# A change to a kernel

A Trainium2 kernel in raw Bass. Each change is traced through the code before it is run; then its result is given, and at the end why.

## The inputs

From the reference program:

~~~python
D_MODEL = 1024
BATCH = 1
SEQ = 2048
DEPTH = 1
CHUNK = 64
N_META = 16
HEAD_DIM = 64
A_HEADS = 8
A_KV_HEADS = 2
A_WINDOW = 128
A_WINDOW_CHUNKS = A_WINDOW // CHUNK
B_HEADS = 8
B_KV_RANK = 128
IDX_HEADS = 8
IDX_DIM = 64
TOPK_MAX = 256
B_Q_BLOCK = 64
D_FF = -(-8 * D_MODEL // (3 * 256)) * 256
DEEPNORM_ALPHA = (2 * DEPTH) ** 0.25
DEEPNORM_BETA = (8 * DEPTH) ** -0.25
A_Q = A_HEADS * HEAD_DIM
A_KV = A_KV_HEADS * HEAD_DIM
B_Q = B_HEADS * HEAD_DIM
IN_COLS = (A_Q, A_KV, A_KV, B_Q, B_KV_RANK, IDX_HEADS * IDX_DIM, IDX_DIM, IDX_HEADS, 2 * D_MODEL)
IN_WIDTH = sum(IN_COLS)
kernel_name = "hybrid_swa_sink_dsa_gated_deepnorm"
_drawn_inputs = setup_inputs
def setup_inputs(seed: int = 0) -> dict:
    key = jax.random.key(seed)
    ks = jax.random.split(key, 24)
    def nrm(k, shape, scale):
        return jax.random.normal(k, shape, jnp.float32) * scale
    beta = DEEPNORM_BETA
    return {
        "x": nrm(ks[0], (BATCH, SEQ, D_MODEL), 1.0),
        "meta_tokens": nrm(ks[1], (N_META, D_MODEL), 1.0),
        "ln0_g": 1.0 + nrm(ks[2], (D_MODEL,), 0.02),
        "ln0_b": nrm(ks[3], (D_MODEL,), 0.02),
        "w_in": nrm(ks[4], (DEPTH, D_MODEL, IN_WIDTH), D_MODEL ** -0.5),
        "b_gate": nrm(ks[5], (DEPTH, 2 * D_MODEL), 0.02),
        "kv_norm_g": 1.0 + nrm(ks[6], (DEPTH, B_KV_RANK), 0.02),
        "w_uk": nrm(ks[7], (DEPTH, B_HEADS, B_KV_RANK, HEAD_DIM), B_KV_RANK ** -0.5),
        "w_uv": nrm(ks[8], (DEPTH, B_HEADS, B_KV_RANK, HEAD_DIM), B_KV_RANK ** -0.5),
        "k_idx_g": 1.0 + nrm(ks[9], (DEPTH, IDX_DIM), 0.02),
        "k_idx_b": nrm(ks[10], (DEPTH, IDX_DIM), 0.02),
        "sinks": nrm(ks[11], (DEPTH, A_HEADS), 0.5),
        "w_o_a": nrm(ks[12], (DEPTH, A_Q, D_MODEL), A_Q ** -0.5 * beta),
        "w_o_b": nrm(ks[13], (DEPTH, B_Q, D_MODEL), B_Q ** -0.5 * beta),
        "w_out": nrm(ks[14], (DEPTH, D_MODEL, D_MODEL), D_MODEL ** -0.5 * beta),
        "ln1_g": 1.0 + nrm(ks[15], (DEPTH, D_MODEL), 0.02),
        "ln1_b": nrm(ks[16], (DEPTH, D_MODEL), 0.02),
        "w_ff_gate": nrm(ks[17], (DEPTH, D_MODEL, D_FF), D_MODEL ** -0.5),
        "w_ff_up": nrm(ks[18], (DEPTH, D_MODEL, D_FF), D_MODEL ** -0.5),
        "w_ff_down": nrm(ks[19], (DEPTH, D_FF, D_MODEL), D_FF ** -0.5 * beta),
        "ln2_g": 1.0 + nrm(ks[20], (DEPTH, D_MODEL), 0.02),
        "ln2_b": nrm(ks[21], (DEPTH, D_MODEL), 0.02),
    }
def setup_inputs(seed=0):
    import zlib
    import numpy as np
    out = dict(_drawn_inputs(seed))
    spreads = {}
    factors = {'meta_tokens': 8.0,
     'b_gate': 8.0,
     'kv_norm_g': 8.0,
     'k_idx_g': 5.134,
     'k_idx_b': 6.364,
     'sinks': 8.0,
     'ln1_g': 2.748,
     'ln1_b': 2.729,
     'ln2_g': 2.953,
     'ln2_b': 2.749}
    for name, (base, spread) in spreads.items():
        noise = np.random.default_rng([zlib.crc32(name.encode()), seed]).standard_normal(out[name].shape)
        drawn = base * np.exp(spread * noise) if base else spread * noise
        out[name] = __import__('jax').numpy.asarray(drawn.astype(out[name].dtype))
    for name, factor in factors.items():
        out[name] = (out[name] * factor).astype(out[name].dtype)
    return out
~~~

## The kernel

This version passes the check below. Parts that the changes do not touch are left out, as marked.

~~~python
from contextlib import ExitStack
import concourse.bass as bass
from concourse import mybir
ALU = mybir.AluOpType
ACT = mybir.ActivationFunctionType
AX = mybir.AxisListType.X
F32 = mybir.dt.float32
F32R = mybir.dt.float32r
I32 = mybir.dt.int32
BF16 = mybir.dt.bfloat16
P = 128
D = 1024
# ... lines 13 to 15 left out
L = SEQ + META
CHUNK = 64
HEADS = 8
DH = 64
# ... lines 20 to 36 left out
TINY, TOP = 2.0 ** -126, 3e38
MANTISSA = 23
EXPONENTS = [64, 32, 16, 8, 4, 2, 1]
ROUNDS = len(EXPONENTS) + 1 + MANTISSA
# ... lines 41 to 44 left out
IDX_AHEAD = 4 * HEADS
LATE = TILES // 2 - 2
LATE_STEPS = {LATE: 37, LATE + 1: 71}
FIRST_STEP, LAST_STEP = -IDX_AHEAD - 7, max(HEADS * (2 * LATE - 2) + 10, STEPS - IDX_AHEAD + 1)
# ... lines 49 to 59 left out
    def sb(self, name, shape, dt=F32):
        return self.enter_context(self.nc.sbuf_tensor(f"{self.tag}_{name}", shape, dt))
# ... lines 62 to 72 left out
def make_identity(nc, pool, ident, ready):
    pool.memset(ident[:, :], 0.0)
    pool.drain()
    pool.affine_select(out=ident[:, :], in_=ident[:, :], compare_op=ALU.not_equal, fill=1.0, base=0,
                       pattern=[[-1, P]], channel_multiplier=1).then_inc(ready, 1)
def width(t):
    return META + P * (t + 1)
# ... lines 80 to 86 left out
def piece_steps():
# ... lines 88 to 93 left out
    steps, lead, passed, total = {}, KT * (-FIRST_STEP - IDX_AHEAD), 0, sum(columns(n) for n in range(-IDX_AHEAD, LAST_STEP + 1))
    done, many_in_all, held_at = 0, KT * len(UNITS), LAST_STEP
    for n in range(FIRST_STEP, LAST_STEP + 1):
# ... lines 97 to 105 left out
        elif n <= held_at + RELOAD_STEPS:
            many = 0
        steps[n] = range(done, done + min(many, KT))
        done = steps[n].stop
    return steps
# ... lines 111 to 121 left out
def project_and_select(nc, x, meta_tokens, ln0_g, ln0_b, w_in, b_gate, kv_norm_g, k_idx_g, k_idx_b, h0, proj, v_nat, h_kept, c_kept, dist_kept, late_score, w_uk, wuk_t):
    c_nat_kept, c_hi_kept, c_lo_kept = c_kept
    with Scope(nc, "pj") as s:
# ... lines 125 to 133 left out
        of_search = (s.sem("iota_ready"), s.sem("scale_ready"), s.sem("wi_loaded"), s.sem("wi_ready"), s.sem("widx_ready"), s.sem("qi_loaded"), s.sem("qi_hi"), s.sem("qi_lo"),
                     s.sem("idx_ready"), s.sem("rel_ready"), s.sem("rel_free"), s.sem("idx_done"), s.sems("count_ready"), s.sems("sign_ready"),
                     s.sems("cand_ready"), s.sems("kth_ready"), s.sem("fix_ready"), s.sem("fix_counted"), s.sem("dist_ready"), s.sem("dist_stored"))
# ... lines 137 to 365 left out
        with Scope(nc, "se") as a:
            w_hi, w_lo = [first_hi, a.sb("w_hi", [P, KT, P], F32R)], [first_lo, a.sb("w_lo", [P, KT, P], F32R)]
            row = [a.sb(f"row{v}", [P, GROUP]) for v in range(3)]
            bias_rows = a.sb("bias_rows", [SPLIT_CHUNKS, P])
            ki_hi = a.sb("ki_hi", [P, L], F32R)
            kg, bias, stats, mean_var = a.sb("kg", [P, DH]), a.sb("bias", [P, SPLIT_CHUNKS]), a.sb("stats", [P, 6]), a.sb("mv", [P, 2])
            square, var_eps = a.sb("square", [P, 1]), a.sb("ve", [P, 2])
            ki_lo = a.sb("ki_lo", [P, L], F32R)
            kb, rstd, neg_scale, undo = a.sb("kb", [P, DH]), a.sb("rstd", [P, 2]), a.sb("neg_scale", [P, HEADS // 2]), a.sb("undo", [P, 2])
            count, wanted, sign = a.sb("count", [P, 2]), a.sb("wanted", [P, 2]), a.sb("sign", [P, 2])
            cg = a.sb("cg", [P, P])
            cin, kin, vin = a.sb("cin", [P, P]), a.sb("kin", [DH, P]), a.sb("vin", [P, P])
            cn, kn, vn = [a.sb(f"cn{u}", [P, P]) for u in range(2)], [a.sb(f"kn{u}", [P, 2, DH]) for u in range(2)], a.sb("vn", [P, P])
            ch, cl = [a.sb(f"ch{u}", [P, P], F32R) for u in range(2)], [a.sb(f"cl{u}", [P, P], F32R) for u in range(2)]
            qi = a.sb("qi", [P, HEADS, P])
            qi_2 = [a.sb(f"qi_2{u}", [P, HEADS, P], F32R) for u in range(2)]
            w_idx = a.sb("w_idx", [P, TILES, HEADS])
            query_key = a.sb("query_key", [P, L])
            dist = a.sb("dist", [P, L])
            score = late_score
            ints = score[1][:, 0, :].bitcast(I32)
            rel = [a.sb(f"rel{u}", [P, WIDEST]) for u in range(RELS)]
            greater, equal = a.sb("greater", [P, L], BF16), a.sb("equal", [P, L], BF16)
# ... lines 389 to 395 stand in the diff
            powers, steps = a.sb("powers", [P, MANTISSA]), a.sb("steps", [P, 2, MANTISSA])
            eights = a.sb("eights", [P, 3, 8])
            half = a.sb("half", [P, 2])
            acc = [a.ps(f"acc{u}", [P, GROUP]) for u in range(2)]
            nat, back = a.ps("nat", [P, 512]), a.ps("back", [P, 512])
            big_i = [a.ps(f"big_i{u}", [P, 1024]) for u in range(2)]
            (w_loaded, hi_ready, lo_ready, acc_ready, acc_copied, stored, h_loaded, g_loaded, key_loaded, nat_ready, square_ready, var_ready,
             rstd_ready, norm_ready, back_ready, key_hi, key_lo, v_stored, n_stored, c_stored) = of_units
            (iota_ready, scale_ready, wi_loaded, wi_ready, widx_ready, qi_loaded, qi_hi, qi_lo, idx_ready, rel_ready, rel_free, idx_done, count_ready,
             sign_ready, cand_ready, kth_ready, fix_ready, fix_counted, dist_ready, dist_stored) = of_search
            KEY_TILES = [(j, min(P, L - j)) for j in range(0, L, P)]
            NK = len(KEY_TILES)
            def cuts(t):
                many = 1 if width(t) < 400 else max(2, len(blocks(t)))
                size = -(-width(t) // many // META) * META
                return [(a, min(size, width(t) - a)) for a in range(0, width(t), size)]
            idx_at = {item: i for i, item in enumerate((m, b) for m in range(STEPS) for b in range(len(cuts(m // HEADS))))}
            def index_blocks(m):
                return len(cuts(m // HEADS)) if 0 <= m < STEPS else 0
            def search_a(n, half):
                q, at = divmod(n + HEADS, 2 * HEADS)
# ... lines 417 to 423 left out
            def score_of(t):
                return score[t // 2 % 2][:, t % 2, 0:width(t)]
            def one(tile, c):
                return tile[:, c:c + 1]
# ... lines 428 to 433 left out
            with nc.Block() as block:
# ... lines 435 to 518 left out
                def _(pool):
                    pool.iota(ints, pattern=[[-1, L]], base=META, channel_multiplier=1).then_inc(iota_ready, 1)
                    pool.memset(half[:, :], -0.5)
                    for e in range(MANTISSA):
                        pool.memset(one(powers, e), 2.0 ** -(e + 1))
                    pool.drain()
                    def low_part(k, quarters=range(4)):
                        for e in quarters:
                            if e == 0:
                                pool.wait_ge(hi_ready, k + 1)
                            of = slice(2 * e, 2 * e + 2)
                            last = pool.tensor_tensor(w_lo[k % 2][:, of, :], raw[k % 2][:, of, :], f32(w_hi[k % 2][:, of, :]), ALU.subtract)
                            if e == 3:
                                last.then_inc(lo_ready, 1)
                    def low_parts(n, quarters):
                        for u in units_in(n):
                            k = UNITS[u][2]
                            if u == LAST_OF_LOAD[k] and k + 2 < len(LOADS):
                                low_part(k + 2, quarters)
                    def inverse_root(j):
                        rows = KEY_TILES[j][1]
                        pool.wait_ge(var_ready, j + 1)
                        pool.tensor_tensor(rstd[0:rows, :], var_eps[0:rows, :], half[0:rows, :], ALU.pow).then_inc(rstd_ready, 1)
                    def low_index(t):
                        pool.drain()
                        pool.wait_ge(qi_hi, t + 1)
                        pool.tensor_tensor(qi_2[t % 2][DH:P, :, :], qi[DH:P, :, :], f32(qi_2[t % 2][DH:P, :, :]), ALU.subtract).then_inc(qi_lo, 1)
# ... lines 546 to 552 stand in the diff
                        pool.tensor_scalar(one(sign, c), one(sign, c), -1.0, None, ALU.add)
                        pool.drain()
                        span = 2 * TOPK - 1 - w
                        pool.tensor_scalar(one(wanted, c), one(sign, c), float(span if c else span * 0.5), 0.0 if c else (w + 1) * 0.5, ALU.mult, ALU.add)
                        pool.drain()
                        if c:
                            pool.tensor_scalar(limit[:, :], one(wanted, c), -1.0, 0.5, ALU.mult, ALU.add)
                            pool.drain()
# ... lines 561 to 567 stand in the diff
                            up, down = 2.0 ** EXPONENTS[r], 2.0 ** -EXPONENTS[r]
                            pool.tensor_scalar(one(step, c), one(count, c), one(wanted, c), up - down, ALU.is_ge, ALU.mult)
                            pool.drain()
                            pool.tensor_scalar(one(cand, c), one(step, c), down, one(cand, c), ALU.add, ALU.mult).then_inc(cand_ready[c], 1)
                        elif r == len(EXPONENTS):
                            pool.tensor_scalar(one(step, c), one(count, c), one(wanted, c), 0.5, ALU.is_ge, ALU.mult)
                            pool.drain()
                            pool.tensor_scalar(one(cand, c), one(step, c), 0.5, one(cand, c), ALU.add, ALU.mult)
                            pool.drain()
                            pool.tensor_scalar(one(cand, c), one(cand, c), -TINY if c else TINY, one(cand, c), ALU.is_le if c else ALU.is_ge, ALU.mult)
# ... lines 578 to 608 stand in the diff
                        pool.drain()
                        pool.tensor_tensor(fix_cand[:, :], one(kth, 1), steps[:, 1, MANTISSA - 1:MANTISSA], ALU.subtract).then_inc(fix_ready, 1)
                        w = width(2 * q + 1)
                        pool.tensor_scalar(one(wanted, 1), one(wanted, 1), 0.5, (w + 1) * 0.5, ALU.mult, ALU.add)
                        pool.drain()
                    def settle_second(q):
                        pool.wait_ge(fix_counted, q)
                        pool.tensor_scalar(one(step, 1), fix_count[:, :], one(wanted, 1), steps[:, 1, MANTISSA - 1:MANTISSA], ALU.is_ge, ALU.mult)
                        pool.drain()
                        pool.tensor_tensor(one(kth, 1), one(kth, 1), one(step, 1), ALU.subtract)
                        pool.drain()
                        pool.tensor_tensor(one(kth, 1), one(kth, 1), one(sign, 1), ALU.mult).then_inc(kth_ready[1], 1)
                        pool.drain()
                    def part_a(n, half):
# ... lines 623 to 632 stand in the diff
                            settle_second(n // (2 * HEADS))
                        if q and r < 0:
                            orient(q, 1)
                        elif q:
                            judge(q, 1, r)
                            if r == ROUNDS - 1:
                                settle_first(q)
                    low_part(1)
                    low_index(0)
                    for n in range(FIRST_STEP, LAST_STEP + 1):
                        m = n + IDX_AHEAD
                        for u in units_behind(n, 1):
                            if u < NK:
                                inverse_root(u)
                        part_a(n, 0)
                        low_parts(n - 2, [0])
                        part_b(n, 0)
                        low_parts(n - 2, [1])
                        part_a(n, 1)
                        low_parts(n - 2, [2])
                        part_b(n, 1)
                        low_parts(n - 2, [3])
# ... lines 655 to 729 left out
                def _(act):
# ... lines 731 to 747 left out
                    def squares(j):
# ... lines 749 to 753 left out
                        act.activation(vn[0:n, :], nat[0:n, 0:P], ACT.Square, accum_out=square[0:n, :])
# ... lines 755 to 773 left out
                    def orient(q):
# ... lines 775 to 778 left out
                        act.activation(junk_s[:, 0:width(t)], score_of(t), ACT.Sign, accum_out=one(count, 1)).then_inc(count_ready[1], 1)
                    def flip(q):
                        t = 2 * q + 1
                        act.wait_ge(sign_ready[1], q)
                        act.activation(score_of(t), score_of(t), ACT.Identity, scale=one(sign, 1))
                        act.drain()
                    def tally(q, r):
                        t, i = 2 * q + 1, r - len(EXPONENTS) - 1
                        if i <= 0:
                            act.wait_ge(cand_ready[1], (len(EXPONENTS) + 2) * (q - 1) + r + 1)
                        else:
                            act.drain()
                            act.activation(verdict[:, :], one(count, 1), ACT.Sign, bias=limit[:, :])
                            act.drain()
                            act.activation(one(cand, 1), verdict[:, :], ACT.Identity, scale=steps[:, 1, i:i + 1], bias=one(cand, 1))
                            act.drain()
                        act.activation(junk_s[:, 0:width(t)], score_of(t), ACT.Sign, bias=one(cand, 1), accum_out=one(count, 1)).then_inc(count_ready[1], 1)
                    def part_b(n, half):
# ... lines 797 to 799 left out
                        elif q:
# ... lines 801 to 812 left out
                    act.sem_inc(widx_ready, 1)
# ... lines 814 to 838 left out
                def _(dve):
                    def normalize(j):
# ... lines 841 to 849 left out
                        dve.sem_inc(var_ready, 1)
# ... lines 851 to 861 left out
                        dve.drain()
                        dve.tensor_copy(kn[j % 2][0:n, 1, :], kn[j % 2][0:n, 0, :]).then_inc(norm_ready, 1)
                    def low_keys(j):
                        first, n = KEY_TILES[j]
                        dve.wait_ge(key_hi, j + 1)
                        dve.tensor_tensor(cl[j % 2][:, 0:n], back[:, 0:n], f32(ch[j % 2][:, 0:n]), ALU.subtract)
                        dve.tensor_tensor(ki_lo[:, first:first + n], back[:, P:P + n], f32(ki_hi[:, first:first + n]), ALU.subtract).then_inc(key_lo, 1)
                    def sum_index(m, b):
                        t, h = divmod(m, HEADS)
                        i = idx_at[m, b]
                        a0, wb = cuts(t)[b]
                        out = score_of(t)[:, a0:a0 + wb]
                        dve.wait_ge(rel_ready, i + 1)
                        if h == 0:
                            dve.tensor_scalar(out, rel[i % RELS][:, 0:wb], w_idx[:, t, h:h + 1], None, ALU.mult).then_inc(rel_free, 1)
                        else:
                            dve.scalar_tensor_tensor(out=out, in0=rel[i % RELS][:, 0:wb], scalar=w_idx[:, t, h:h + 1], in1=out,
                                                     op0=ALU.mult, op1=ALU.add).then_inc(rel_free, 1)
                        dve.drain()
                    def hide(t):
                        dve.memset(score_of(t)[0:DH, width(t) - CHUNK:width(t)], -BIG)
# ... lines 883 to 900 stand in the diff
                        dve.tensor_scalar(greater[:, 0:width(t)], score_of(t), fix_cand[:, :], None, ALU.is_ge, ALU.add,
# ... lines 902 to 908 stand in the diff
                        c, w, x = t % 2, width(t), score_of(t)
                        dve.tensor_scalar(greater[:, 0:w], x, one(kth, c), None, ALU.is_gt, ALU.add, accum_out=one(above, c))
                        dve.drain()
                    def mark_equal(t):
                        c, w, x = t % 2, width(t), score_of(t)
                        dve.tensor_scalar(equal[:, 0:w], x, one(kth, c), None, ALU.is_equal)
                        dve.tensor_scalar(one(left, c), one(above, c), -1.0, float(TOPK), ALU.mult, ALU.add)
                        dve.drain()
                    def number_equal(t):
                        c, w, x = t % 2, width(t), score_of(t)
                        dve.tensor_tensor_scan(x, equal[:, 0:w], equal[:, 0:w], 0.0, ALU.add, ALU.max)
                        dve.drain()
                    def choose(t):
                        c, w, x = t % 2, width(t), score_of(t)
                        dve.scalar_tensor_tensor(out=equal[:, 0:w], in0=x, scalar=one(left, c), in1=equal[:, 0:w], op0=ALU.is_le, op1=ALU.mult)
                        dve.drain()
                    def join(t):
                        w = width(t)
                        dve.tensor_tensor(equal[:, 0:w], equal[:, 0:w], greater[:, 0:w], ALU.add)
                        dve.drain()
                    def mask(t):
# ... lines 930 to 934 left out
                    def first_pair():
                        low = dist[:, 0:width(1)]
                        dve.tensor_scalar(low, score_of(1), -1.0, None, ALU.mult)
# ... lines 938 to 943 left out
                        dve.tensor_scalar(one(kth, 1), eights[:, 2, 0:1], -1.0, None, ALU.mult)
# ... lines 945 to 971 left out
                    def distances(t):
# ... lines 973 to 981 left out
                        dve.sem_inc(dist_ready, 1)
                    def part_a(n, half):
# ... lines 984 to 986 left out
                        elif q:
# ... lines 988 to 993 left out
                    dve.sem_inc(scale_ready, 1)
# ... lines 995 to 1027 left out
def attention(nc, proj, v_nat, wuk_t, w_uv, sinks, attn, c_kept, dist_kept, score, done_with):
    c_nat_kept, c_hi_kept, c_lo_kept = c_kept
    with Scope(nc, "at") as s:
# ... lines 1031 to 1057 left out
        junk_v, junk_s = s.sb("junk_v", [P, L], BF16), s.sb("junk_s", [P, L], BF16)
        undo = s.sb("undo", [P, 4])
        count, wanted, sign = s.sb("count", [P, 2]), s.sb("wanted", [P, 2]), s.sb("sign", [P, 2])
        step, base, cand = s.sb("step", [P, 2]), s.sb("base", [P, 2]), s.sb("cand", [P, 2])
        kth, fix_count, fix_cand = s.sb("kth", [P, 4]), s.sb("fix_count", [P, 1]), s.sb("fix_cand", [P, 1])
        limit, verdict = s.sb("limit", [P, 1]), s.sb("verdict", [P, 1])
        above, left = s.sb("above", [P, 2]), s.sb("left", [P, 2])
        powers, steps = s.sb("powers", [P, MANTISSA]), s.sb("steps", [P, 2, MANTISSA])
# ... lines 1066 to 1073 left out
        count_ready, sign_ready, cand_ready, kth_ready = s.sems("count_ready"), s.sems("sign_ready"), s.sems("cand_ready"), s.sems("kth_ready")
# ... lines 1075 to 1123 left out
        def late_round(n):
            for q, first in LATE_STEPS.items():
                if first <= n <= first + ROUNDS + 2:
# ... lines 1127 to 1132 left out
        def one(tile, c):
            return tile[:, c:c + 1]
        def of_parity(tile, n):
            return tile[:, :, :].rearrange("p (j e) q -> p j e q", e=2)[:, :, n, :]
        with nc.Block() as block:
# ... lines 1138 to 1203 left out
            def _(pool):
                make_identity(nc, pool, ident, id_ready)
                pool.iota(u_b[0][:, :].bitcast(I32), pattern=[[-1, L]], base=META, channel_multiplier=1)
                for e in range(MANTISSA):
                    pool.memset(one(powers, e), 2.0 ** -(e + 1))
                pool.iota(ints[:, 0:META], pattern=[[-1, META]], base=META, channel_multiplier=1)
                pool.iota(ints[:, META:WA], pattern=[[-1, WIN]], base=CHUNK, channel_multiplier=1)
# ... lines 1211 to 1216 left out
                pool.sem_inc(iota_ready, 1)
# ... lines 1218 to 1239 left out
                def orient(q, c):
                    w = width(2 * q + c)
                    pool.wait_ge(count_ready[c], 1 + nth(q, ROUNDS + 1))
                    pool.tensor_scalar(one(sign, c), one(count, c), float(2 * TOPK - w if c else TOPK), 2.0, ALU.is_ge, ALU.mult)
                    pool.memset(one(cand, c), -1.0 if c else 1.0)
                    pool.drain()
                    pool.tensor_scalar(one(sign, c), one(sign, c), -1.0, None, ALU.add)
                    pool.drain()
                    span = 2 * TOPK - 1 - w
                    pool.tensor_scalar(one(wanted, c), one(sign, c), float(span if c else span * 0.5), 0.0 if c else (w + 1) * 0.5, ALU.mult, ALU.add)
                    pool.drain()
                    if c:
                        pool.tensor_scalar(limit[:, :], one(wanted, c), -1.0, 0.5, ALU.mult, ALU.add)
                        pool.drain()
                    pool.sem_inc(sign_ready[c], 1)
                    pool.sem_inc(cand_ready[c], 1)
                def judge(q, c, r):
                    if c and len(EXPONENTS) < r < ROUNDS - 1:
                        return
                    pool.wait_ge(count_ready[c], 2 + r + nth(q, ROUNDS + 1))
                    if r < len(EXPONENTS):
                        up, down = 2.0 ** EXPONENTS[r], 2.0 ** -EXPONENTS[r]
                        pool.tensor_scalar(one(step, c), one(count, c), one(wanted, c), up - down, ALU.is_ge, ALU.mult)
                        pool.drain()
                        pool.tensor_scalar(one(cand, c), one(step, c), down, one(cand, c), ALU.add, ALU.mult).then_inc(cand_ready[c], 1)
                    elif r == len(EXPONENTS):
                        pool.tensor_scalar(one(step, c), one(count, c), one(wanted, c), 0.5, ALU.is_ge, ALU.mult)
                        pool.drain()
                        pool.tensor_scalar(one(cand, c), one(step, c), 0.5, one(cand, c), ALU.add, ALU.mult)
                        pool.drain()
                        pool.tensor_scalar(one(cand, c), one(cand, c), -TINY if c else TINY, one(cand, c), ALU.is_le if c else ALU.is_ge, ALU.mult)
                        pool.drain()
                        pool.tensor_scalar(steps[:, c, :], powers[:, :], one(cand, c), None, ALU.mult)
                        pool.drain()
                        pool.tensor_tensor(one(base, c), one(cand, c), steps[:, c, 1:2], ALU.add)
                        pool.tensor_tensor(one(cand, c), one(cand, c), steps[:, c, 0:1], ALU.add).then_inc(cand_ready[c], 1)
                    elif c:
                        pool.tensor_scalar(one(step, c), one(count, c), one(wanted, c), -1.0, ALU.is_ge, ALU.add)
                        pool.drain()
                        pool.tensor_tensor(one(step, c), one(step, c), steps[:, c, MANTISSA - 1:MANTISSA], ALU.mult)
                        pool.drain()
                        pool.tensor_tensor(one(kth, k_of(c, q)), one(cand, c), one(step, c), ALU.add)
                    else:
                        i = r - len(EXPONENTS) - 1
                        pool.tensor_scalar(one(step, c), one(count, c), one(wanted, c), steps[:, c, i:i + 1], ALU.is_ge, ALU.mult)
                        pool.drain()
                        if i < MANTISSA - 1:
                            pool.tensor_tensor(one(cand, c), one(base, c), one(step, c), ALU.add).then_inc(cand_ready[c], 1)
                            pool.drain()
                            after = min(i + 2, MANTISSA - 1)
                            pool.tensor_tensor(one(base, c), one(cand, c), steps[:, c, after:after + 1], ALU.subtract)
                        else:
                            pool.tensor_tensor(one(kth, k_of(c, q)), one(base, c), one(step, c), ALU.add)
                    pool.drain()
                def settle_a(q):
                    pool.tensor_scalar(one(undo, k_of(0, q)), one(sign, 0), 1.0, None, ALU.mult)
                    pool.tensor_tensor(one(kth, k_of(0, q)), one(kth, k_of(0, q)), one(sign, 0), ALU.mult)
                    pool.drain()
                    pool.sem_inc(kth_ready[0], 1)
                def settle_first(q):
                    pool.tensor_scalar(one(undo, k_of(1, q)), one(sign, 1), 1.0, None, ALU.mult)
                    pool.tensor_scalar(one(kth, k_of(1, q)), one(kth, k_of(1, q)), -1.0, None, ALU.mult)
                    pool.drain()
                    pool.tensor_tensor(fix_cand[:, :], one(kth, k_of(1, q)), steps[:, 1, MANTISSA - 1:MANTISSA], ALU.subtract).then_inc(fix_ready, 1)
                    w = width(2 * q + 1)
                    pool.tensor_scalar(one(wanted, 1), one(wanted, 1), 0.5, (w + 1) * 0.5, ALU.mult, ALU.add)
                    pool.drain()
                def settle_second(q):
                    pool.wait_ge(fix_counted, 1 + nth(q, 1))
                    pool.tensor_scalar(one(step, 1), fix_count[:, :], one(wanted, 1), steps[:, 1, MANTISSA - 1:MANTISSA], ALU.is_ge, ALU.mult)
                    pool.drain()
                    pool.tensor_tensor(one(kth, k_of(1, q)), one(kth, k_of(1, q)), one(step, 1), ALU.subtract)
                    pool.drain()
                    pool.tensor_tensor(one(kth, k_of(1, q)), one(kth, k_of(1, q)), one(sign, 1), ALU.mult).then_inc(kth_ready[1], 1)
                    pool.drain()
                def search(n):
# ... lines 1316 to 1319 left out
                    if q and 0 <= r < ROUNDS:
                        judge(q, 0, r)
                        judge(q, 1, r)
                    if r == ROUNDS - 1:
                        settle_a(q)
                        settle_first(q)
                    if r == ROUNDS + 1:
# ... lines 1327 to 1345 left out
            def _(pe):
# ... lines 1347 to 1379 left out
                def transpose(item):
# ... lines 1381 to 1384 left out
                    elif f == 0:
# ... lines 1386 to 1396 left out
                def weigh(item):
# ... lines 1398 to 1418 left out
                    if kind == "window" and f == 3:
                        pe.drain()
                        pe.sem_inc(misc_ready, 1)
# ... lines 1422 to 1487 left out
            def _(act):
# ... lines 1489 to 1491 left out
                def latent_exp(n):
# ... lines 1493 to 1495 left out
                    act.activation(u_b[n % 3][:, 0:width(t)], u_b[n % 3][:, 0:width(t)], ACT.Exp, bias=min_b[:, c, len(blocks(t)) - 1:len(blocks(t))],
                                   scale=-1.0, accum_out=den_b[:, c:c + 1]).then_inc(p_ready, 1)
                def window_exp(t, n):
# ... lines 1499 to 1501 left out
                    for h in (2 * n, 2 * n + 1):
                        last = act.activation(u_a[:, h, :], u_a[:, h, :], ACT.Exp, bias=bias_a[:, h:h + 1], scale=2.0 ** -(h + 1),
                                              accum_out=den_a[:, h:h + 1])
# ... lines 1505 to 1520 left out
                def evacuate_product(branch, t):
# ... lines 1522 to 1524 left out
                    act.sem_inc(raw_ready, 1)
                    act.sem_inc(misc_free, 1)
                def store(branch, t):
# ... lines 1528 to 1533 left out
                    act.sem_inc(out_ready, 1)
                def orient(q):
                    t = 2 * q + 1
                    act.activation(junk_s[:, 0:width(t)], late(t), ACT.Sign, accum_out=one(count, 1)).then_inc(count_ready[1], 1)
                def flip(q):
                    t = 2 * q + 1
                    act.wait_ge(sign_ready[1], 1 + nth(q, 1))
                    act.activation(late(t), late(t), ACT.Identity, scale=one(sign, 1))
                    act.drain()
                def tally(q, r):
                    t, i = 2 * q + 1, r - len(EXPONENTS) - 1
                    if i <= 0:
                        act.wait_ge(cand_ready[1], r + 1 + nth(q, len(EXPONENTS) + 2))
                    else:
                        act.drain()
                        act.activation(verdict[:, :], one(count, 1), ACT.Sign, bias=limit[:, :])
                        act.drain()
                        act.activation(one(cand, 1), verdict[:, :], ACT.Identity, scale=steps[:, 1, i:i + 1], bias=one(cand, 1))
                        act.drain()
                    act.activation(junk_s[:, 0:width(t)], late(t), ACT.Sign, bias=one(cand, 1), accum_out=one(count, 1)).then_inc(count_ready[1], 1)
                def search(n):
# ... lines 1555 to 1559 left out
                    if q and 0 <= r < ROUNDS:
# ... lines 1561 to 1596 left out
            def _(dve):
                def latent(n, b):
# ... lines 1599 to 1612 left out
                    if b + 1 == len(blocks(t)):
                        dve.drain()
                        dve.sem_inc(u_ready, 1)
# ... lines 1616 to 1646 left out
                def restore(t):
                    c, x = t % 2, late(t)
                    dve.wait_ge(kth_ready[c], 1 + nth(t // 2, 1))
                    dve.tensor_scalar(x, x, one(undo, k_of(c, t // 2)), None, ALU.mult)
                    dve.drain()
                def mark_above(t):
                    c, w, x = t % 2, width(t), late(t)
                    dve.tensor_scalar(greater[:, 0:w], x, one(kth, k_of(c, t // 2)), None, ALU.is_gt, ALU.add, accum_out=one(above, c))
                    dve.drain()
                def mark_equal(t):
                    c, w, x = t % 2, width(t), late(t)
                    dve.tensor_scalar(equal[:, 0:w], x, one(kth, k_of(c, t // 2)), None, ALU.is_equal)
# ... lines 1659 to 1700 left out
                def orient(q):
                    t = 2 * q
                    dve.tensor_scalar(junk_v[:, 0:width(t)], late(t), 0.0, None, ALU.is_ge, ALU.add, accum_out=one(count, 0)).then_inc(count_ready[0], 1)
                def flip(q):
                    dve.wait_ge(sign_ready[0], 1 + nth(q, 1))
                    dve.tensor_scalar(late(2 * q), late(2 * q), one(sign, 0), None, ALU.mult)
                    dve.drain()
                def tally(q, r):
                    t = 2 * q
                    dve.wait_ge(cand_ready[0], r + 1 + nth(q, ROUNDS))
                    dve.tensor_scalar(junk_v[:, 0:width(t)], late(t), one(cand, 0), None, ALU.is_ge, ALU.add,
                                      accum_out=one(count, 0)).then_inc(count_ready[0], 1)
                def tally_fix(q):
                    t = 2 * q + 1
                    dve.wait_ge(fix_ready, 1 + nth(q, 1))
                    dve.tensor_scalar(junk_v[:, 0:width(t)], late(t), fix_cand[:, :], None, ALU.is_ge, ALU.add,
                                      accum_out=fix_count[:, :]).then_inc(fix_counted, 1)
                def search(n):
# ... lines 1719 to 1723 left out
                    if q and 0 <= r < ROUNDS:
                        tally(q, r)
                    if r == ROUNDS:
# ... lines 1727 to 1751 left out
                dve.sem_inc(const_ready, 1)
# ... lines 1753 to 1771 left out
def mix_and_ffn(nc, proj, attn, h0, h1_turned_d, h1_nat, comb, f_kept, down_comb, w_o_a, w_o_b, w_out, ln1_g, ln1_b, w_gate, w_up, w_down,
                ln2_g, ln2_b, out, outer):
    with Scope(nc, "ff") as s:
# ... lines 1775 to 1865 left out
        Z, X, W = 0, 2, 4
# ... lines 1867 to 1897 left out
        with nc.Block() as block:
            @block.sync
            def _(sp):
# ... lines 1901 to 1913 left out
                def load_w_out(g, c):
# ... lines 1915 to 1917 left out
                    elif g:
# ... lines 1919 to 1963 left out
                def load_raw(j):
# ... lines 1965 to 1967 left out
                    elif j < 2:
# ... lines 1969 to 2102 left out
            def _(pool):
# ... lines 2104 to 2121 left out
                def combine(i):
# ... lines 2123 to 2133 left out
                    pool.sem_inc(job_done, 1)
# ... lines 2135 to 2144 left out
                for g in range(NG):
# ... lines 2146 to 2150 left out
                    for c in range(KT):
                        if c + 2 < KT:
                            low_part(g, KT + c + 2)
                        elif g + 1 < NG:
# ... lines 2155 to 2180 left out
            def _(act):
# ... lines 2182 to 2235 left out
                def high_h(piece):
# ... lines 2237 to 2240 left out
                    elif q < 3:
                        act.wait_ge(att_lo_ready, KT * NG)
                        act.wait_ge(w_used[1], use1(NG - 1, KT - 1) + 1)
                    elif q < 6:
# ... lines 2245 to 2262 left out
                def snapshot(step):
# ... lines 2264 to 2267 left out
                    elif q == 4:
                        act.wait_ge(feat_ready, 1)
                    act.activation(snap[:, 2 * m + (q == 2), :], bank[:, Z + m, :], ACT.Copy).then_inc(snapped, 1)
                def silu(it, nth, c):
                    if c == 0:
                        if it == 1:
                            act.wait_ge(nat_stored, 16 * NG)
                        elif it:
                            act.wait_ge(feat_stored[c], 16 * (it - 1))
                            act.wait_ge(fsum_ready, 4 * (it - 1))
                    elif it:
# ... lines 2279 to 2281 left out
                    elif c == 3:
# ... lines 2283 to 2389 left out
            def _(dve):
# ... lines 2391 to 2393 left out
                def mix(g, n):
# ... lines 2395 to 2401 left out
                    dve.sem_inc(gates_used[u], 1)
                    dve.sem_inc(pair_free[pair], 1)
# ... lines 2404 to 2460 left out
                def feature(it, nth, c):
                    dve.drain()
                    dve.wait_ge(silu_ready, 4 * it + {0: 1, 1: 3, 2: 2, 3: 4}[nth])
                    if nth == 2:
                        dve.wait_ge(product_ready, f_step(it, 5, 1) + 1)
                        up = bank[:, Z + 1, :]
                    else:
                        up = snap[:, 2 + int(nth == 3), :]
                    dve.tensor_tensor(quadrant(it, c), quadrant(it, c), up, ALU.mult).then_inc(feat_ready, 1)
# ... lines 2470 to 2473 left out
                def feature_sum(it, j):
# ... lines 2475 to 2479 left out
                    elif j == 0:
# ... lines 2481 to 2499 left out
                def combine(i):
# ... lines 2501 to 2510 left out
                    dve.sem_inc(job_done, 1)
# ... lines 2512 to 2607 left out
            def _(pe):
# ... lines 2609 to 2611 left out
                def turned(dst, u, first, count, hi, lo, hi_first, waits=None):
                    for c in range(count):
# ... lines 2614 to 2616 left out
                        last = matmul3(pe, dst, w_hi[u][:, w], w_lo[u][:, w], hi[:, hi_first + c, :], lo[:, hi_first + c, :],
                                       c == 0, c == count - 1)
# ... lines 2619 to 2626 left out
                def natural(u, first, last_one, hi, lo, at, order=range(TPG), free=None):
# ... lines 2628 to 2637 left out
                    if last_one:
                        pe.drain()
                        pe.sem_inc(w_used[u], 1)
# ... lines 2641 to 2659 left out
                def product(step):
# ... lines 2661 to 2668 left out
                    elif q == 0 and m == 0:
                        pe.wait_ge(silu_ready, 4 * it - 2)
                    elif q == 0:
                        pe.wait_ge(feat_ready, 4 * it - 2)
                    elif q == 1:
                        pe.wait_ge(corner_ready, 6 * it - 5 + m)
                    elif q == 3:
# ... lines 2676 to 2685 left out
                def down(d):
# ... lines 2687 to 2718 left out
                for d in range(D_STEPS):
                    down(d)
# ... lines 2721 to 2763 left out
~~~

## The check

Each version is built for the chip and then run in the instruction-level simulator with its race detector on. The run must end, and the outputs must be finite and agree with the reference within bounds. A version can fail by a data race, a semaphore race, a deadlock, NaN or inf, wrong values, a read of memory that it has not written, or a refusal by the build. The simulator fills memory that was never written with NaN and refuses most reads of bytes that still belong to an earlier tile. The race detector takes semaphore waits and drains, with what follows from them, as order. Queue order serves between TensorE's matmuls and transposes, except in the row-tile case below; on another engine it does not order a compute instruction's write after an earlier compute instruction's read, whatever the distance. It also counts as data races, when nothing orders them, two engines on one PSUM bank and 32-partition quadrant, reads included; two matmuls from different row tiles of one tiling mode into one bank and quadrant; and two Pool instructions in which different Q7 cores both read or both write the same 16 partitions, the cores being counted from each operand's start partition. A wait on an engine's compute instruction covers its earlier compute instructions. Most reads of SBUF or PSUM bytes last written under another tensor's name are refused, padding included.

## Change 1, to the kernel above

~~~diff
--- before.py
+++ after.py
@@ -389,7 +389,7 @@
             junk_v, junk_s = a.sb("junk_v", [P, L], BF16), a.sb("junk_s", [P, L], BF16)
             wi_all = dist[0:HEADS, 0:SEQ]
             wuk = rel[0][:, 0:HEADS * DH]
-            step, base, cand = a.sb("step", [P, 2]), a.sb("base", [P, 2]), a.sb("cand", [P, 2])
+            step, cand = a.sb("step", [P, 2]), a.sb("cand", [P, 2])
             kth, fix_count, fix_cand = a.sb("kth", [P, 2]), a.sb("fix_count", [P, 1]), a.sb("fix_cand", [P, 1])
             limit, verdict = a.sb("limit", [P, 1]), a.sb("verdict", [P, 1])
             above, left = a.sb("above", [P, 2]), a.sb("left", [P, 2])
@@ -546,7 +546,7 @@
                         pool.drain()
                     def orient(q, c):
                         w = width(2 * q + c)
-                        pool.wait_ge(count_ready[c], (ROUNDS + 1) * (q - 1) + 1)
+                        pool.wait_ge(count_ready[c], (ROUNDS + 1 if c else 1) * (q - 1) + 1)
                         pool.tensor_scalar(one(sign, c), one(count, c), float(2 * TOPK - w if c else TOPK), 2.0, ALU.is_ge, ALU.mult)
                         pool.memset(one(cand, c), -1.0 if c else 1.0)
                         pool.drain()
@@ -561,7 +561,7 @@
                         pool.sem_inc(sign_ready[c], 1)
                         pool.sem_inc(cand_ready[c], 1)
                     def judge(q, c, r):
-                        if c and len(EXPONENTS) < r < ROUNDS - 1:
+                        if len(EXPONENTS) < r < ROUNDS - 1:
                             return
                         pool.wait_ge(count_ready[c], (ROUNDS + 1) * (q - 1) + 2 + r)
                         if r < len(EXPONENTS):
@@ -578,31 +578,14 @@
                             pool.drain()
                             pool.tensor_scalar(steps[:, c, :], powers[:, :], one(cand, c), None, ALU.mult)
                             pool.drain()
-                            pool.tensor_tensor(one(base, c), one(cand, c), steps[:, c, 1:2], ALU.add)
                             pool.tensor_tensor(one(cand, c), one(cand, c), steps[:, c, 0:1], ALU.add).then_inc(cand_ready[c], 1)
-                        elif c:
+                        else:
                             pool.tensor_scalar(one(step, c), one(count, c), one(wanted, c), -1.0, ALU.is_ge, ALU.add)
                             pool.drain()
                             pool.tensor_tensor(one(step, c), one(step, c), steps[:, c, MANTISSA - 1:MANTISSA], ALU.mult)
                             pool.drain()
                             pool.tensor_tensor(one(kth, c), one(cand, c), one(step, c), ALU.add)
-                        else:
-                            i = r - len(EXPONENTS) - 1
-                            pool.tensor_scalar(one(step, c), one(count, c), one(wanted, c), steps[:, c, i:i + 1], ALU.is_ge, ALU.mult)
-                            pool.drain()
-                            if i < MANTISSA - 1:
-                                pool.tensor_tensor(one(cand, c), one(base, c), one(step, c), ALU.add).then_inc(cand_ready[c], 1)
-                                pool.drain()
-                                after = min(i + 2, MANTISSA - 1)
-                                pool.tensor_tensor(one(base, c), one(cand, c), steps[:, c, after:after + 1], ALU.subtract)
-                            else:
-                                pool.tensor_tensor(one(kth, c), one(base, c), one(step, c), ALU.add)
                         pool.drain()
-                    def settle_a(q):
-                        pool.tensor_scalar(one(undo, 0), one(sign, 0), 1.0, None, ALU.mult)
-                        pool.tensor_tensor(one(kth, 0), one(kth, 0), one(sign, 0), ALU.mult)
-                        pool.drain()
-                        pool.sem_inc(kth_ready[0], 1)
                     def settle_first(q):
                         pool.tensor_scalar(one(undo, 1), one(sign, 1), 1.0, None, ALU.mult)
                         pool.tensor_scalar(one(kth, 1), one(kth, 1), -1.0, None, ALU.mult)
@@ -623,10 +606,6 @@
                         q, r = search_a(n, half)
                         if q and r < 0:
                             orient(q, 0)
-                        elif q:
-                            judge(q, 0, r)
-                            if r == ROUNDS - 1:
-                                settle_a(q)
                     def part_b(n, half):
                         q, r = search_b(n, half)
                         if n > 0 and n % (2 * HEADS) == 0 and half == 0 and n // (2 * HEADS) < LATE:
@@ -883,18 +862,48 @@
                         dve.drain()
                         dve.sem_inc(idx_done, 1)
                     def orient(q):
-                        if q > 1:
-                            dve.wait_ge(kth_ready[0], q - 1)
                         dve.tensor_scalar(junk_v[:, 0:width(2 * q)], score_of(2 * q), 0.0, None, ALU.is_ge, ALU.add, accum_out=one(count, 0)).then_inc(count_ready[0], 1)
                     def flip(q):
                         dve.wait_ge(sign_ready[0], q)
                         dve.tensor_scalar(score_of(2 * q), score_of(2 * q), one(sign, 0), None, ALU.mult)
                         dve.drain()
+                    def decide(r):
+                        dve.drain()
+                        if r < len(EXPONENTS):
+                            up, down = 2.0 ** EXPONENTS[r], 2.0 ** -EXPONENTS[r]
+                            dve.tensor_scalar(one(step, 0), one(count, 0), one(wanted, 0), up - down, ALU.is_ge, ALU.mult)
+                            dve.drain()
+                            dve.tensor_scalar(one(cand, 0), one(step, 0), down, one(cand, 0), ALU.add, ALU.mult)
+                        elif r == len(EXPONENTS):
+                            dve.tensor_scalar(one(step, 0), one(count, 0), one(wanted, 0), 0.5, ALU.is_ge, ALU.mult)
+                            dve.drain()
+                            dve.tensor_scalar(one(cand, 0), one(step, 0), 0.5, one(cand, 0), ALU.add, ALU.mult)
+                            dve.drain()
+                            dve.tensor_scalar(one(cand, 0), one(cand, 0), TINY, one(cand, 0), ALU.is_ge, ALU.mult)
+                            dve.drain()
+                            dve.tensor_scalar(steps[:, 0, :], powers[:, :], one(cand, 0), None, ALU.mult)
+                            dve.drain()
+                            dve.tensor_tensor(one(cand, 0), one(cand, 0), steps[:, 0, 0:1], ALU.add)
+                        else:
+                            i = r - len(EXPONENTS) - 1
+                            below = min(i + 1, MANTISSA - 1)
+                            dve.tensor_scalar(one(step, 0), one(count, 0), one(wanted, 0), steps[:, 0, i:i + 1], ALU.is_ge, ALU.mult)
+                            dve.drain()
+                            dve.scalar_tensor_tensor(out=one(kth if i == MANTISSA - 1 else cand, 0), in0=one(cand, 0), scalar=steps[:, 0, below:below + 1],
+                                                     in1=one(step, 0), op0=ALU.subtract, op1=ALU.add)
+                        dve.drain()
                     def tally(q, r):
                         t = 2 * q
-                        dve.wait_ge(cand_ready[0], ROUNDS * (q - 1) + r + 1)
-                        dve.tensor_scalar(junk_v[:, 0:width(t)], score_of(t), one(cand, 0), None, ALU.is_ge, ALU.add,
-                                          accum_out=one(count, 0)).then_inc(count_ready[0], 1)
+                        if r == 0:
+                            dve.wait_ge(cand_ready[0], q)
+                        else:
+                            decide(r - 1)
+                        dve.tensor_scalar(junk_v[:, 0:width(t)], score_of(t), one(cand, 0), None, ALU.is_ge, ALU.add, accum_out=one(count, 0))
+                        if r == ROUNDS - 1:
+                            decide(r)
+                            dve.tensor_scalar(one(undo, 0), one(sign, 0), 1.0, None, ALU.mult)
+                            dve.tensor_tensor(one(kth, 0), one(kth, 0), one(sign, 0), ALU.mult)
+                            dve.drain()
                     def tally_fix(q):
                         t = 2 * q + 1
                         dve.wait_ge(fix_ready, q)
@@ -902,7 +911,8 @@
                                           accum_out=fix_count[:, :]).then_inc(fix_counted, 1)
                     def restore(t):
                         c, x = t % 2, score_of(t)
-                        dve.wait_ge(kth_ready[c], t // 2)
+                        if c:
+                            dve.wait_ge(kth_ready[1], t // 2)
                         dve.tensor_scalar(x, x, one(undo, c), None, ALU.mult)
                         dve.drain()
                     def mark_above(t):
~~~

### Trace

1. Hunks in order.
   - (a) `se` drops `base` ([P, 2] fp32, 8 bytes per partition) and keeps `step`, `cand`.
   - (b) Pool `orient` waits on `count_ready[c]` with stride 1 for c = 0, and still 32 for c = 1.
   - (c) Pool `judge` returns for every c in rounds 8 to 29.
   - (d) `judge` loses the `base` write and the c = 0 branch; `settle_a` goes.
   - (e) Pool `part_a` only orients.
   - (f) DVE `orient` loses its `kth_ready[0]` wait. `decide(r)` is new and uses `step`, `cand`, `steps`, `kth` column 0.
   - (g) DVE `tally` waits on `cand_ready[0]` only at r = 0 and writes `undo[0]`, `kth[0]` after the last round.
   - (h) `restore` waits on `kth_ready[1]` only for odd t.

2. Semaphore counts for c = 0. `ROUNDS` is 7 + 1 + 23 = 31.
   - `count_ready[0]` is now raised only in DVE `orient`, once per q. Pool waits for 1*(q-1)+1 = q: 1 at q = 1, 3 at q = 3, 5 at q = 5.
   - `sign_ready[0]` and `cand_ready[0]` are raised once each by Pool `orient`, after a drain. `flip` waits for q and tally round 0 waits for q.
   - Each value has one meeting increment. A round trip DVE orient, Pool orient, DVE flip has no cycle.

3. Are the counts for c = 1 disturbed? ACT still makes 1 + 31 = 32 increments per q, and Pool still waits for 32(q-1)+1 and 32(q-1)+2+r. `cand_ready[1]` gets 1 + 7 + 1 = 9 per q, which is `len(EXPONENTS) + 2`. Unchanged.

4. Arithmetic of the new bisection. Let C be the candidate in round 7 from which `steps` is formed and s_i = C·2^-(i+1).
   - The old code held base = C + s1, cand = C + s0. At i = 0 it formed base + step = C + s1 + step. The new one forms (C + s0) − s1 + step, and s0 − s1 = s1, so the value is the same.
   - Middle, i = 10: old base was cand − s_{min(9+2, 22)} = cand − s11; new `below` is 11. Same.
   - Last, i = 22: old base came from i = 21 with `after` = min(23, 22) = 22. New `below` = min(23, 22) = 22, output `kth`. Same.
   - `op0=ALU.subtract` with in0 = cand and scalar = steps gives cand − s, then `op1=ALU.add` with in1 = step. The operand order is right.

5. Round pairing. `tally(q, r)` runs `decide(r - 1)` and then counts; r = 1 decides 0, r = 8 decides 7 (the `steps` write), r = 9 decides i = 0. At r = 30 it decides 29 (i = 21), counts, then decides 30 (i = 22). All 31 decisions occur, each on the count just taken.

6. Same-engine hazards inside DVE. The Trainium skill's VectorE page warns that the per-op flush does not make a read after write safe, so explicit order is needed.
   - `decide` opens with `dve.drain()`, covering the accumulator output `count[0]` and the tally's read of `cand[0]`.
   - Each dependent pair in the three branches has a drain between, and the function ends with one.
   - Does the tally that follows find `cand` settled? The final drain closes it.
   - After `decide(30)`, `undo[0]` and `kth[0]` are written from `sign[0]`; they do not depend on each other and a drain follows.
   - Tally 0 rewrites `count[0]` and `junk_v` after orient wrote them: the drain in `flip` lies between, since tally 0 must use flipped scores. The call lines 984 to 993 are left out and unchanged.

7. Pool against DVE on column 0. Pool `orient(q+1, 0)` reads `count[0]` and overwrites `sign[0]`, `cand[0]`, `wanted[0]`, all of which DVE used for q. Is there a write-after-read gap? Pool waits for count q + 1, raised by an instruction behind the last drain of `tally(q, 30)`, so every use has finished. In reverse, DVE overwrites `count[0]` in tally 0 only after `sign_ready[0]`, which follows Pool's read and drain. `wanted[0]` is drained before `cand_ready[0]` rises.

8. The removed wait in DVE `orient` on `kth_ready[0] >= q - 1` protected Pool's work on the previous q. That work is now on DVE and drained. `restore` for even t needs `undo[0]`. In the old code it waited for a value Pool raised only after DVE's count of round 30, so in DVE program order it already followed that tally; the drain there now orders it.

9. First writers. `powers` is written by Pool memsets and a `pool.drain()`, before Pool's first `cand_ready[0]` increment; DVE reads it at round 7 after that wait. `steps[:, 0, :]` is written by DVE in round 7 before its first read there. Pool uses only `steps[:, 1, :]`, and the columns of `step` are likewise split.

10. Removed Pool waits: `count_ready[0]` at each round also kept Pool behind DVE. What relied on it?
    - `settle_first(q)` and `judge(q, 1, 30)` write `kth[1]`, `undo[1]`, which DVE read in `restore`, `mark_above`, `mark_equal` for tile 2q−1. Pool still waits for ACT's `count_ready[1]`. ACT fills `rel` buffers that DVE frees with `rel_free` in each `sum_index`. ACT's `rel_free` wait and the steps of the marks are in lines left out, but the marks follow `kth_ready[1]` at the start of a 16-step period and the overwrite comes at its end. With indexing running 32 steps ahead, the frees seen by then would lie behind the marks.
    - `fix_cand`: `settle_second(q-1)` waited for `fix_counted`, so DVE's read is over.
    - `low_part` waits on `hi_ready`, `inverse_root` on `var_ready`, `low_index` on `qi_hi`.

11. Pool cores. `low_index` starts at partition 64, so its cores differ from those of full-width instructions. It opens with a drain, and the context line after its body is `pool.drain()`; the vanished judge was not what separated them.

12. Legality. All new operands are fp32 SBUF columns on DVE, starting at partition 0, so no two inputs sit in different quadrants. The `scalar_tensor_tensor` form with a pointer scalar is already used in `sum_index`. Mixed immediate and pointer scalars are both fp32. Removing `base` frees space; the printed `se` lines have no remaining use, and attention allocates its own `base`.

13. Weighing. No fault is found. The riskiest access is Pool's end-of-period write of `kth[1]` without the former per-round waits on DVE; ACT's `count_ready[1]` with the `rel_free` chain is expected to order it. On column 0 the line that closes the handover is `pool.wait_ge(count_ready[c], (ROUNDS + 1 if c else 1) * (q - 1) + 1)`. The forecast is a pass with identical values; what remains is risk in unseen lines.

Verdict before the run: it passes the check (chance of passing: 87 in 100).

### Result

The version passed the check. It also gave the right result on a Trainium2 chip.

## Why change 1 passed

A near version deadlocked:

~~~text
DeadlockException: Deadlock detected!
simulate(): machine quiescent with 41 timeline(s) still parked — deadlock:
  core 0 I-2104: parked on SemWait { wait: SyncWait { sync_type: semaphore, id: 122, ant_name: Some("pj_norm_ready"), wait_mode: sem_ge_imm, wait_value: Some(11), wait_reg: None }, receive_overhead_ns: 0 }
  core 0 I-2629: parked on SemWait { wait: SyncWait { sync_type: semaphore, id: 143, ant_name: Some("pj_count_ready0"), wait_mode: sem_ge_imm, wait_value: Some(1), wait_reg: None }, receive_overhead_ns: 35 }
[cut]
~~~

From that version to this one:

~~~diff
--- before.py
+++ after.py
@@ -863,6 +863,5 @@
                         dve.sem_inc(idx_done, 1)
                     def orient(q):
-                        if q > 1:
-                            dve.tensor_scalar(junk_v[:, 0:width(2 * q)], score_of(2 * q), 0.0, None, ALU.is_ge, ALU.add, accum_out=one(count, 0)).then_inc(count_ready[0], 1)
+                        dve.tensor_scalar(junk_v[:, 0:width(2 * q)], score_of(2 * q), 0.0, None, ALU.is_ge, ALU.add, accum_out=one(count, 0)).then_inc(count_ready[0], 1)
                     def flip(q):
                         dve.wait_ge(sign_ready[0], q)
~~~

The easiest break was the remaining column 0 handshake between Pool and DVE. Moving the rounds to DVE leaves one increment of `count_ready[0]` per q, the `.then_inc(count_ready[0], 1)` in DVE `orient`. The Pool side expects exactly that: `(ROUNDS + 1 if c else 1) * (q - 1) + 1` is q for c = 0. So q = 1 waits for 1 and meets the first increment, and q = 2 waits for 2. The rule, from the code, is that each awaited value must be reached by increments that are actually issued.

The near version put that instruction under `if q > 1:`. The search of q = 1 then raised nothing while Pool `orient(1, 0)` still waited. Its message shows `pj_count_ready0` parked at `wait_value: Some(1)`. DVE would next need `sign_ready[0]` from that same Pool code, so neither could go on. The parked `pj_norm_ready` wait for 11 is likely a consequence.

The unconditional count is also safe without the old `kth_ready[0]` wait. The previous decisions now run on DVE, and `decide` and the tail of `tally` end in `dve.drain()`. Pool writes `sign`, `wanted` and `cand` of the next q only after that later count. The candidate values stay equal, because `steps[:, 0, below:below + 1]` is subtracted from `cand` where `base` held the same sum.

The trace in hindsight. The forecast was right. Step 2 decided it, with DVE `orient` raising `count_ready[0]` "once per q" against Pool's wait for q; step 7 closed the column 0 handover. Step 10 rested on left-out lines for where the marks stand and for ACT's `rel_free` wait. It also passed over a remaining tie: Pool still waits on `count_ready[0]` once per q before the later `judge(q, 1, 30)`. Step 6 leaned on left-out calls for `flip` coming before tally 0. The result settles both doubts for the simulator's race detector. The right result on a chip agrees with it but proves no ordering.

To carry over. When per-round decisions move from one engine to another, recount the increments left on each shared semaphore and match them to the waits from the first search onward, the q = 1 case included.
